# A change to a kernel

A Trainium2 kernel in raw Bass. Each change is traced through the code before it is run; then its result is given, and at the end why.

## The inputs

From the reference program:

~~~python
D_MODEL = 1024
BATCH = 1
SEQ = 1024
DEPTH = 2
GRID_W = 64
CTX_LEN = 256
HEAD_DIM = 64
BLOCK = 128
EPS = 1e-6
ROPE_BASE = 10000.0
DIFF_HEADS = 4
DIFF_V = 2 * HEAD_DIM
SWA_Q_HEADS = 8
SWA_KV_HEADS = 2
SWA_GROUP = SWA_Q_HEADS // SWA_KV_HEADS
WINDOW = 128
MLA_HEADS = 8
MLA_Q_LORA = 512
MLA_KV_LORA = 256
MLA_NOPE = 64
MLA_ROPE = 32
MLA_QK = MLA_NOPE + MLA_ROPE
MLA_V = 64
NA_HEADS = 8
NA_ROWS_MAX = 8
NA_COLS = 16
D_FF = 4 * D_MODEL
N_EVEN = (DEPTH + 1) // 2
N_ODD = DEPTH // 2
EVEN_SPLITS = (DIFF_HEADS * 2 * HEAD_DIM, DIFF_HEADS * 2 * HEAD_DIM, DIFF_HEADS * DIFF_V,
               SWA_Q_HEADS * HEAD_DIM, SWA_KV_HEADS * HEAD_DIM, SWA_KV_HEADS * HEAD_DIM)
ODD_SPLITS = (MLA_Q_LORA, MLA_KV_LORA, MLA_ROPE,
              NA_HEADS * HEAD_DIM, NA_HEADS * HEAD_DIM, NA_HEADS * HEAD_DIM)
EVEN_IN = sum(EVEN_SPLITS)
ODD_IN = sum(ODD_SPLITS)
MIX_OUT = DIFF_HEADS * DIFF_V + SWA_Q_HEADS * HEAD_DIM
kernel_name = 'hybrid_diffusion_prefix_trunk'
~~~

The reference program's inputs, by name, type and shape:

~~~text
x: float32 [1, 1024, 1024]
c: float32 [1, 1024]
ctx: float32 [1, 256, 1024]
c_ctx: float32 [1024]
ada_w: float32 [2, 1024, 6144]
ada_b: float32 [2, 6144]
norm1_g: float32 [2, 1024]
norm2_g: float32 [2, 1024]
w_out: float32 [2, 1024, 1024]
mlp_w1: float32 [2, 1024, 4096]
mlp_w2: float32 [2, 4096, 1024]
ev_w_in: float32 [1, 1024, 2304]
diff_q_g: float32 [1, 64]
diff_k_g: float32 [1, 64]
diff_lam: float32 [1, 4, 64]
diff_subln_g: float32 [1, 128]
swa_q_g: float32 [1, 64]
swa_k_g: float32 [1, 64]
swa_sink: float32 [1, 8]
od_w_in: float32 [1, 1024, 2336]
mla_qa_g: float32 [1, 512]
mla_kva_g: float32 [1, 256]
mla_wq_up: float32 [1, 512, 768]
mla_wkv_up: float32 [1, 256, 1024]
mla_q_g: float32 [1, 96]
mla_k_g: float32 [1, 96]
na_q_g: float32 [1, 64]
na_k_g: float32 [1, 64]
na_rpb: float32 [1, 8, 15, 31]
~~~

## The kernel

This version passes the check below. Parts that the changes do not touch are left out, as marked.

~~~python
from collections import namedtuple
from contextlib import ExitStack, contextmanager
import math
import numpy as np
import concourse.bass as bass
from concourse import mybir
ALU = mybir.AluOpType
ACT = mybir.ActivationFunctionType
AX = mybir.AxisListType
F32 = mybir.dt.float32
F32R = mybir.dt.float32r
P = 128
D_MODEL = 1024
KT = D_MODEL // P
SEQ = 1024
CTX = 256
TOK = SEQ + CTX
NT = TOK // P
LT = SEQ // P
GRID_W = 64
HD = 64
EPS = 1e-6
MASKED = -2.0 ** 100
DIFF_HEADS = 4
LAM_INIT = 0.8 - 0.6 * math.exp(0.0)
# ... lines 26 to 31 stand in the diff
RPB_R, RPB_C = 2 * NA_ROWS - 1, 2 * NA_COLS - 1
PADW = 2 * GRID_W - 1
def f32(ap):
    return ap.bitcast(F32)
class Phases:
    def __init__(self, nc):
        self.nc, self.before = nc, None
    @contextmanager
    def phase(self, name, sems):
        st = ExitStack()
        s = namedtuple("Semaphores", sems)(*[st.enter_context(self.nc.semaphore(f"{name}_{n}")) for n in sems.split()])
        yield s
        if self.before is not None:
            self.before[0].close()
        self.before = (st, s)
    def clear_before(self, sp):
        if self.before is not None:
            for sem in self.before[1]:
                sp.sem_clear(sem)
    def end(self):
        with self.nc.Block() as block:
            @block.sync
            def _(sp):
# ... lines 55 to 60 left out
def shape_constants():
    out = {}
    def rope(rot):
        t = np.arange(SEQ, dtype=np.int32)
        row, col = (t // GRID_W).astype(np.float32), (t % GRID_W).astype(np.float32)
# ... lines 66 to 73 left out
        both = np.stack([cos, sin]).astype(np.float32)
# ... lines 75 to 79 left out
    before, after = np.where(c >= q, 0, MASKED), np.where(c <= q, 0, MASKED)
# ... lines 81 to 86 left out
    out["cmaskT"] = np.tile(col.T, (2, 2))
    first, last = np.zeros((2, P, P), np.float32)
# ... lines 89 to 93 left out
class Core:
    def __init__(self, nc, st, ins, out):
        self.nc, self.ins, self.out = nc, ins, out
        self.phases = Phases(nc)
        def sb(name, shape, dt=F32):
            return st.enter_context(nc.sbuf_tensor(name, shape, dt))
# ... lines 100 to 104 left out
        self.ones = sb("ones_sb", [P, P])
        self.identr = sb("identr_sb", [P, P], F32R)
        self.onesr = sb("onesr_sb", [P, P], F32R)
        self.eps = sb("eps_sb", [P, 1])
        self.ps = st.enter_context(nc.psum_tensor("ps", [P, 8, 512], F32))
# ... lines 110 to 121 left out
        self.bias = dram("rpb_bias", [GRID_W, NA_HEADS * RPB_R, GRID_W])
        self.biasT = dram("rpb_biasT", [GRID_W, RPB_R + 1, NA_HEADS, GRID_W])
def opening(k):
# ... lines 125 to 127 left out
    with k.phases.phase("open", names) as s, ExitStack() as st:
        def sb(name, shape, dt=F32):
            return st.enter_context(nc.sbuf_tensor(name, shape, dt))
        HALF = D_MODEL // 2
        HF = HALF // P
        N_HALVES = 6 * D_MODEL // HALF
        XB, WB = 4, 3
        rows = sb("rows", [48, P])
# ... lines 136 to 147 left out
        TB, CB, AB = 0, 4, 6
# ... lines 149 to 153 left out
        with nc.Block() as block:
            @block.sync
            def _(sp):
# ... lines 157 to 174 left out
            def _(pe):
# ... lines 176 to 221 left out
            def _(act):
# ... lines 223 to 254 left out
            def _(dve):
# ... lines 256 to 284 left out
                def modulation(n):
                    j, f0 = n // 2, (n % 2) * HF
                    dve.wait_ge(s.colT, n + 1)
                    part = k.ps[:, CB + n % 2, 0:2 * HF].rearrange("p (f a) -> p f a", a=2)
# ... lines 289 to 320 left out
def project(k, name, layer, w_in, col0, n_cols, units, keeps_h, sums_at=None):
# ... lines 322 to 334 left out
    RAW, LAG, MB, TB = 6, 2, 4, 4
    v_width = max(u.v for u in units)
# ... lines 337 to 341 left out
    with k.phases.phase(name, names) as s, ExitStack() as st:
        def sb(nm, shape, dt=F32):
            return st.enter_context(nc.sbuf_tensor(f"{name}_{nm}", shape, dt))
        wh, wl = sb("wh", [P, KT, n_cols], F32R), sb("wl", [P, KT, n_cols], F32R)
        raw = sb("wraw", [P, RAW, 512])
# ... lines 347 to 363 left out
        with nc.Block() as block:
            @block.sync
            def _(sp):
# ... lines 367 to 415 left out
            def _(pe):
# ... lines 417 to 454 left out
            def _(act):
                def modulate(t, tiles):
# ... lines 457 to 459 left out
                    for f in tiles:
                        a = nc.scalar.activation(h[:, f], h[:, f], ACT.Identity, scale=k.mods[:, layer, 1, f, w:w + 1],
                                                 bias=k.mods[:, layer, 0, f, w:w + 1])
# ... lines 463 to 489 left out
                def values(n):
                    u, x = units[jobs[n][1]], nth_value[n]
                    act.wait_ge(s.mm, n + 1)
                    if x >= 2:
                        act.wait_ge(vd[x % 2], 16 * (x // 2))
                    nc.scalar.copy(vst[:, x % 2, 0:u.v], k.ps[:, n % MB, u.heads * HD:u.heads * HD + u.v]).then_inc(s.vc, 1)
# ... lines 496 to 529 left out
            def _(dve):
# ... lines 531 to 539 left out
                def low_part(n):
                    H, x = units[jobs[n][1]].heads, nth_head[n]
                    dve.wait_ge(s.hi, x + 1)
                    nc.vector.tensor_tensor(qh[:, x % 2, 0:H, 1], y[:, x % 2, 0:H * HD].rearrange("p (h d) -> p h d", d=HD),
                                            f32(qh[:, x % 2, 0:H, 0]), ALU.subtract).then_inc(s.lo, 1)
# ... lines 545 to 607 left out
            def _(pool):
# ... lines 609 to 643 left out
        self.heads_gain, self.gain_scale, self.base, self.values = heads_gain, gain_scale, base, values
        self.width, self.up = rank + extra, w_up.shape[1]
def project_low_rank(k, name, layer, w_in, q, kv):
    nc = k.nc
    H, D, R = MLA_HEADS, MLA_QK, MLA_ROPE
# ... lines 649 to 656 left out
    RT = [x.rank // P for x in ranks]
# ... lines 658 to 660 left out
    RAW, LAG = 3, 2
    IB, LB, UB, TB = (0, 7), 1, 3, 5
    names = ("gains scaled ropec hl0 hl1 wr0 wr1 wr2 whi wlo mm sql rl rli low ah alo at atc up kr kq kb ka ku kc rk kx vc "
             "sqd red y root ri yn w u yf hi lo tr tc qd0 qd1 qd2 qd3 vd")
    with k.phases.phase(name, names) as s, ExitStack() as st:
        def sb(nm, shape, dt=F32):
            return st.enter_context(nc.sbuf_tensor(f"{name}_{nm}", shape, dt))
# ... lines 668 to 671 left out
        raw = sb("raw", [P, RAW, 1024])
# ... lines 673 to 695 left out
        with nc.Block() as block:
            @block.sync
            def _(sp):
# ... lines 699 to 742 left out
            def _(pe):
# ... lines 744 to 807 left out
            def _(act):
# ... lines 809 to 833 left out
                def stage_low(n):
# ... lines 835 to 837 left out
                    rt = RT[jobs[n][1]]
# ... lines 839 to 852 left out
                def roots(n):
                    act.wait_ge(s.red, n + 1)
                    bias = k.eps[:]
                    if n in nth_value:
                        v = nth_value[n]
                        act.wait_ge(s.kb, v + 1)
                        bias = kbias[:, v % 2:v % 2 + 1]
# ... lines 860 to 895 left out
            def _(dve):
                def cut(x):
                    r, f, up = slices[x]
                    dve.wait_ge(s.whi, x + 1)
                    hi, lo = (uh[r][:, f], ul[r][:, f]) if up else (wh[r][:, f], wl[r][:, f])
# ... lines 901 to 916 left out
                def low_part(n):
                    dve.wait_ge(s.hi, n + 1)
                    nc.vector.tensor_tensor(qh[:, n % 2, :, 1], y[:], f32(qh[:, n % 2, :, 0]), ALU.subtract).then_inc(s.lo, 1)
                def heads(n):
                    (t, r), me = jobs[n], n + 1
                    values = n in nth_value
# ... lines 923 to 929 left out
                    dve.wait_ge(s.ri, me)
                    nc.vector.tensor_tensor(y[:, :, 0:w], src, rs[:].unsqueeze(2).broadcast_to([P, H, w]), ALU.mult).then_inc(s.y, 1)
# ... lines 932 to 947 left out
                    for b in range(2):
                        nc.vector.tensor_tensor(v5(u_[:])[:, :, :, b], v5(rot)[:, :, :, 1 - b],
                                                sin[:, :, :, b].broadcast_to([P, H, 2, R // 4]), ALU.mult).then_inc(s.u, 1)
                    dve.wait_ge(s.u, 2 * x + 2)
                    nc.vector.tensor_tensor(rot, rot, rope[:, 0, t].unsqueeze(1).broadcast_to([P, H, R]), ALU.mult).then_inc(s.w, 1)
                    dve.wait_ge(s.w, x + 1)
                    nc.vector.tensor_tensor(rot, rot, u_[:], ALU.add).then_inc(s.yf, 1)
# ... lines 955 to 971 left out
            def _(pool):
# ... lines 973 to 975 left out
                for n in value_jobs:
# ... lines 977 to 979 left out
                    if v:
                        pool.wait_ge(s.rk, v)
                    nc.gpsimd.tensor_tensor(a, kr[:, v % 2], gain[1][:, MLA_NOPE:D], ALU.mult).then_inc(s.ka, 1)
                    pool.wait_ge(s.ka, v + 1)
                    for b in range(2):
                        nc.gpsimd.tensor_tensor(v4(u)[:, :, b], v4(a)[:, :, 1 - b], v4(rope[:, 1, t])[:, :, b], ALU.mult).then_inc(s.ku, 1)
                    pool.wait_ge(s.ku, 2 * v + 2)
                    nc.gpsimd.tensor_tensor(a, a, rope[:, 0, t], ALU.mult).then_inc(s.kc, 1)
                    pool.wait_ge(s.kc, v + 1)
                    if v:
                        pool.wait_ge(s.kx, v)
                    nc.gpsimd.tensor_tensor(done, a, u, ALU.add).then_inc(s.rk, 1)
class BiasSpread:
    NAMES = "zero rows rowsR wide wideR turned bias"
    HR = NA_HEADS * RPB_R
    def __init__(self, k, rpb):
        self.k, self.rpb = k, rpb
    def tiles(self, sb):
        self.rows, self.rowsR = sb("pad_rows", [self.HR, PADW + 1]), sb("pad_rowsR", [self.HR, PADW + 1])
        self.wide = sb("pad_wide", [self.HR, GRID_W * (PADW + 1)])
# ... lines 1000 to 1017 stand in the diff
        sp.dma_start(self.rows[:, mid:mid + RPB_C], self.rpb.rearrange("h r c -> (h r) c")).then_inc(s.rows, 16)
        for r in range(RPB_R):
            at = (RPB_R - 1 - r) * NA_HEADS
            sp.dma_start(self.rowsR[at:at + NA_HEADS, mid:mid + RPB_C], self.rpb[:, r]).then_inc(s.rowsR, 16)
        sp.wait_ge(s.wide, 1)
        sp.dma_start(self.k.bias.rearrange("c r k -> r c k"), self.falling()).then_inc(s.bias, 16)
    def last_store(self, s, sp):
        sp.wait_ge(s.turned, 1)
        sp.dma_start(self.k.biasT[:, 0:RPB_R].rearrange("k r h c -> (r h) k c"), self.turned[:]).then_inc(s.bias, 16)
class Piece:
    def __init__(self, q, runs, masks=(), bias=None):
        self.q, self.masks, self.bias = q, masks, bias
        self.tiles, self.mm, col = [], [], 0
        for key, n in runs:
            for c in range(0, n, P):
                self.tiles.append(((key + c) // P, min(P, n - c)))
            while n:
                m = min(n, 512 - col % 512)
                if self.mm and self.mm[-1][0] + self.mm[-1][2] == col and self.mm[-1][1] + self.mm[-1][2] == key and col % 512:
                    self.mm[-1] = (self.mm[-1][0], self.mm[-1][1], self.mm[-1][2] + m)
                else:
                    self.mm.append((col, key, m))
                col, key, n = col + m, key + m, n - m
        self.width = col
def window_pieces():
    out = []
    for q in range(LT):
        lo, hi = max(0, q - 1), min(LT, q + 2)
        masks = ([(0, CTX)] if q > 0 else []) + ([(1, CTX + (q + 1 - lo) * P)] if q < LT - 1 else [])
        out.append(Piece(q, [(SEQ, CTX), (lo * P, (hi - lo) * P)], masks=masks))
    return out + [Piece(q, [(SEQ, CTX)]) for q in range(LT, NT)]
def neighbour_pieces():
    out = []
    for q in range(LT):
        rows = [min(max(r - NA_ROWS // 2, 0), 2 * LT - NA_ROWS) for r in (2 * q, 2 * q + 1)]
        n = rows[1] - rows[0] + NA_ROWS
        n += n % 2
        out.append(Piece(q, [(SEQ, CTX), (rows[0] * GRID_W, n * GRID_W)],
                         bias=(rows[0] - 2 * q + NA_ROWS - 1, n, rows[1] > rows[0])))
# ... lines 1057 to 1063 left out
class Step:
    def __init__(self, block, key, q, n, first, last):
        self.block, self.key, self.q, self.n, self.first, self.last = block, key, q, n, first, last
def steps_of_head(pieces):
    seen = [[t for t, _ in u.tiles] for u in pieces]
    out, blocks = [], []
    for b, q0 in enumerate(range(0, len(pieces), 4)):
        tiles = range(q0, min(q0 + 4, len(pieces)))
        blocks.append((q0, len(tiles)))
        for key in [LT] + list(range(LT)) + list(range(LT + 1, NT)):
            qs = [q for q in tiles if key in seen[q]]
            if qs:
                assert qs == list(range(qs[0], qs[-1] + 1))
                out.append(Step(b, key, qs[0], len(qs), key == LT, key == NT - 1))
    return out, blocks
def attend(k, name, pieces, heads, load_head, parts, v_width, mix, mix_col, sink=None, bias=None, beside=None):
    nc = k.nc
    NQ = len(pieces)
    PAIRS = heads // 2
    BANK = 512
# ... lines 1084 to 1095 stand in the diff
    place = [V] * NU
# ... lines 1097 to 1120 stand in the diff
        top, rowsum = sb("top", [P, 2]), sb("ls", [P, 4])
        o_sb = sb("o", [P, 2, NQ, v_width])
        if sink is not None:
            sinkm, esink = sb("sinkm", [P, BLOCKS, 4]), sb("es", [P, BLOCKS, 4])
            wmask, wband = sb("wm", [P, 2, P], F32R), sb("wb", [P, 3, P], F32R)
            sinks = sb("sinks", [P, heads])
        if bias is not None:
            BR, ND = 2 * NA_ROWS - 2, NA_ROWS - 1
            raw, rawT = sb("br", [P, 2, BR, GRID_W]), sb("brT", [P, 2, ND, P])
            b_sb, bT = sb("b", [P, 2, BR, GRID_W], F32R), sb("bT", [P, 2, 2, ND, P], F32R)
            cmask, cmaskT = sb("cm", [P, GRID_W]), sb("cmT", [P, P])
            rmask = sb("rm", [P, 4, P], F32R)
        mtab = sb("mtab", [P, 5, P]) if sink is not None or bias is not None else None
        tables = 3 if sink is not None or bias is not None else 0
        if beside is not None:
            beside.tiles(sb)
        def rough_scores():
            return k.ps[:, 0:RB].rearrange("p b c -> p (b c)")
        def scores(x):
            return k.ps[:, RB + x % SB]
        def nth(i, x):
            return i * V + x + 1
        def unit_nth(i, u):
            return i * NU + u + 1
        def block_nth(i, b):
            return i * BLOCKS + b + 1
# ... lines 1147 to 1160 left out
        def added(p, t):
            out = []
            if t.key < LT and sink is not None:
                e = t.q - t.key + 1
                out.append((t.q, t.n, wband[:, e:e + t.n].rearrange("p e q -> p (e q)")))
            if t.key < LT and bias is not None:
                e = t.q - t.key + ND // 2
                for part in range(2):
                    out.append((t.q, t.n, bT[:, p, part, e:e + t.n].rearrange("p e q -> p (e q)")))
                for q in range(t.q, t.q + t.n):
                    if pieces[q].bias[2] and abs(t.key - q) == 2:
                        out.append((q, 1, rmask[:, 2 if t.key < q else 3]))
            return out
        with nc.Block() as block:
            @block.sync
            def _(sp):
                k.phases.clear_before(sp)
                if sink is not None:
                    sp.dma_start(mtab[:, 0:2], k.ins["wmask"]).then_inc(s.tab, 16)
                    sp.dma_start(mtab[:, 2:5], k.ins["wband"]).then_inc(s.tab, 16)
                    sp.dma_start(sinks[:], sink.unsqueeze(0).broadcast_to([P, heads])).then_inc(s.tab, 16)
                if bias is not None:
                    sp.dma_start(cmask[:], k.ins["cmask"]).then_inc(s.tab, 16)
                    sp.dma_start(cmaskT[:], k.ins["cmaskT"]).then_inc(s.tab, 16)
                    sp.dma_start(mtab[:, 0:4], k.ins["rmask"]).then_inc(s.tab, 16)
                def fetch(i, p, free):
                    if bias is not None:
                        if free:
                            wait_then_store(sp, s.bp, (i - 1) * 2 + p + 1, s.mk)
# ... lines 1190 to 1196 stand in the diff
                        fetch(0, 1, False)
                        if beside is not None:
                            beside.loads(s, sp)
                    for p in range(2):
                        if not last:
                            fetch(i + 1, p, True)
                        wait_then_store(sp, s.o, i * BLOCKS + (p + 1) * NB, s.mk)
                        dst = mix.rearrange("(t p) d -> p t d", p=P)[:, 0:NQ, bass.ds((i * 2 + p) * v_width + mix_col, v_width)]
                        sp.dma_start(dst, o_sb[:, p]).then_inc(s.st0 if p == 0 else s.st1, 16)
                    if first and beside is not None:
                        beside.last_store(s, sp)
                walk(sp, PAIRS, pair)
                if beside is not None:
                    sp.wait_ge(s.bias, 32)
                sp.wait_ge(s.st0, 16 * PAIRS)
                sp.wait_ge(s.st1, 16 * PAIRS)
            @block.tensor
# ... lines 1214 to 1219 stand in the diff
                    if u % NQ == 0:
                        pe.wait_ge(s.ld0 if p == 0 else s.ld1, i * 16 * loads + 16 * loads)
                        if bias is not None:
                            pe.wait_ge(s.bp, i * 2 + p + 1)
                    if free:
# ... lines 1225 to 1262 stand in the diff
                        pe.wait_ge(s.o, block_nth(i, b - 1))
                    for j in range(head_blocks[b % NB][1]):
                        mm = pe.transpose(k.ps[:, TB, j * P:j * P + v_width + 1], oT_sb[:, b % 2, j * P:(j + 1) * P],
                                          k.ident[0:v_width + 1, 0:v_width + 1])
                    mm.then_inc(s.oT, 1)
                def pair(i, first, last):
                    for x in range(V):
                        if first and x == 0:
# ... lines 1271 to 1292 stand in the diff
                    nc.scalar.activation(esink[:, b, 0:n], sinkm[:, b, 0:n], ACT.Exp).then_inc(s.es, 1)
                def exps(i, x, first):
                    t = head_steps[x % NS]
# ... lines 1296 to 1302 stand in the diff
                        act.wait_ge(s.oT, block_nth(i, b - 2))
                    n = head_blocks[b % NB][1] * P
                    nc.scalar.copy(oT_sb[:, b % 2, 0:n], k.ps[0:v_width + 1, OB, 0:n]).then_inc(s.ocp, 1)
                def pair(i, first, last):
# ... lines 1307 to 1322 stand in the diff
                    nc.vector.tensor_copy(wmask[:], mtab[:, 0:2]).then_inc(s.rt, 1)
# ... lines 1324 to 1345 stand in the diff
                        nc.vector.tensor_reduce(top[:, u % 2:u % 2 + 1], here, AX.X, ALU.max).then_inc(s.top, 1)
                        dve.wait_ge(s.top, unit_nth(i, u))
                        nc.vector.tensor_scalar(m, top[:, u % 2:u % 2 + 1], sinks[:, bass.ds(i * 2 + p, 1)], -1.0,
                                                ALU.max, ALU.mult).then_inc(s.nm, 1)
                        dve.wait_ge(s.nm, unit_nth(i, u))
                    else:
# ... lines 1352 to 1358 stand in the diff
                        if not first:
                            dve.wait_ge(s.es, block_nth(i - 1, b))
                        nc.vector.tensor_scalar(sinkm[:, b, 0:n], f32(negmax[:, b, 0:n]), sinks[:, bass.ds(i * 2 + p, 1)], None,
                                                ALU.add).then_inc(s.sm, 1)
                def result(i, b, first):
                    p, (q0, n) = b // NB, head_blocks[b % NB]
                    me = block_nth(i, b)
                    turned = k.ps[:, TB].rearrange("p (j c) -> p j c", c=P)[:, 0:n]
                    dve.wait_ge(s.oT, me)
                    total = turned[:, :, v_width]
                    if sink is not None:
                        dve.wait_ge(s.es, me)
                        nc.vector.tensor_tensor(rowsum[:, 0:n], total, esink[:, b, 0:n], ALU.add).then_inc(s.ls, 1)
                        dve.wait_ge(s.ls, me)
                        total = rowsum[:, 0:n]
                    nc.vector.reciprocal(rowsum[:, 0:n], total).then_inc(s.ri, 1)
                    dve.wait_ge(s.ri, me)
                    if not first and b % NB == 0:
# ... lines 1377 to 1396 stand in the diff
                if beside is not None:
                    beside.on_gpsimd(s, pool)
def stacked_loader(qk, q_base, k_index, v_dram, v_index, v_width, n_q):
# ... lines 1400 to 1423 stand in the diff
    def load(sp, i, p, place, placeT, sem):
        first_row = (i * 2 + p) * RPB_R + 1
        for q in range(2):
            sp.dma_start(place[q * GRID_W:(q + 1) * GRID_W],
                         k.bias[:, bass.ds(first_row - q, 2 * NA_ROWS - 2)]).then_inc(sem, 16)
            for key in range(2):
                first = 1 + q - key
                rows = k.biasT[:, first:first + 2 * NA_ROWS - 2].rearrange("k (d two) h c -> k d two h c", two=2)[:, :, 0]
                sp.dma_start(placeT[key * GRID_W:(key + 1) * GRID_W, :, q * GRID_W:(q + 1) * GRID_W],
                             rows[:, :, bass.ds(i * 2 + p, 1)].squeeze(2)).then_inc(sem, 16)
    return load
def attend_diff(k, name, ins):
    nc = k.nc
    pieces = [Piece(q, [(0, TOK)]) for q in range(LT)] + [Piece(q, [(SEQ, CTX)]) for q in range(LT, NT)]
    NQ, V, PAIRS, DV = NT, 2 * NT, DIFF_HEADS // 2, 2 * HD
    names = "ld0 ld1 lam lp lr le l1 nl S mx ex r1 c mix T ev pv r0 o st0 st1"
    with k.phases.phase(name, names) as s, ExitStack() as st:
        def sb(nm, shape, dt=F32):
            return st.enter_context(nc.sbuf_tensor(f"{name}_{nm}", shape, dt))
        q_sb = sb("q", [P, 2, 2, TOK], F32R)
        k_sb = sb("k", [P, 2, 2, 2, TOK], F32R)
        v_sb = sb("v", [P, 2, NT, DV])
        e_sb = sb("e", [P, 3, 2, TOK])
        pt_sb = sb("pt", [P, 2, NT, P])
        negmax = sb("nm", [P, 2, 2])
        rowsum = sb("ls", [P, 4, 2])
        r1, coef, r0 = sb("r1", [P, 2]), sb("c", [P, 2]), sb("r0", [P, 2])
        o_sb = sb("o", [P, 2, NQ, DV])
        lam4, lprod, lsum, nlam = sb("lam4", [P, 4, HD]), sb("lprod", [P, 2, HD]), sb("lsum", [P, 2]), sb("nlam", [P, 1])
        TB, OB = 6, 7
        def scores(b):
            return k.ps[:, 3 * b:3 * b + 3].rearrange("p b c -> p (b c)")
        def nth(i, v):
            return i * V + v + 1
# ... lines 1458 to 1468 left out
        with nc.Block() as block:
            @block.sync
            def _(sp):
                k.phases.clear_before(sp)
                sp.dma_start(lam4[:], ins["diff_lam"][0].unsqueeze(0).broadcast_to([P, 4, HD])).then_inc(s.lam, 16)
                def fetch(i, p):
                    sem = s.ld0 if p == 0 else s.ld1
                    hd = i * 2 + p
                    for m in range(2):
                        sp.dma_start(f32(q_sb[:, p, m]), k.qkA[hd * 2 + m]).then_inc(sem, 16)
                        for part in range(2):
                            for half in range(2):
                                sp.dma_start(f32(k_sb[half * HD:(half + 1) * HD, p, m, part]),
                                             k.qkA[8 + hd * 2 + m, part * HD:(part + 1) * HD]).then_inc(sem, 16)
                    sp.dma_start(v_sb[:, p], k.vA.rearrange("(t p) d -> p t d", p=P)[:, :, hd * DV:(hd + 1) * DV]).then_inc(sem, 16)
                fetch(0, 0)
                fetch(0, 1)
                for i in range(PAIRS):
                    for p in range(2):
                        sp.wait_ge(s.o, i * V + (p + 1) * NQ)
# ... lines 1489 to 1491 left out
                        sp.dma_start(dst, o_sb[:, p]).then_inc(s.st0 if p == 0 else s.st1, 16)
# ... lines 1493 to 1495 left out
            def _(pe):
# ... lines 1497 to 1517 left out
                def values(i, v, c):
                    u = pieces[v % NQ]
                    nt = len(u.tiles)
                    pe.wait_ge(s.ev, turn_nth(i, v, c))
                    if c == 0 and (i or v):
                        pe.wait_ge(s.o, nth(i, v - 1))
                    for x in range(4 * c, min(4 * c + 4, nt)):
                        mm = pe.matmul(k.ps[:, OB, 0:DV], pt_sb[:, v % 2, x], v_sb[:, v // NQ, u.tiles[x][0]],
                                       start=(x == 0), stop=(x == nt - 1))
                    if c == turns(v) - 1:
                        mm.then_inc(s.pv, 1)
# ... lines 1529 to 1544 left out
            def _(act):
# ... lines 1546 to 1556 left out
                def evacuate(i, v, c):
# ... lines 1558 to 1560 left out
                    lo, hi = 4 * c, min(4 * c + 4, len(pieces[v % NQ].tiles))
# ... lines 1562 to 1577 left out
            def _(dve):
# ... lines 1579 to 1633 left out
def layer_end(k, name, layer, n_tok, parts, w_out, w1, w2, subln=None, following=None):
# ... lines 1635 to 1637 left out
    SB = len(chunks)
    C, F, U = FF // FFC, FFC // P, FFC // P + KT
    NP, NU = len(parts), len(parts) * KT
# ... lines 1641 to 1643 left out
    AB = A_COLS // P
    RB = 4
# ... lines 1646 to 1658 left out
    with k.phases.phase(name, names) as s, ExitStack() as st:
        def sb(nm, shape, dt=F32):
            return st.enter_context(nc.sbuf_tensor(f"{name}_{nm}", shape, dt))
# ... lines 1662 to 1664 left out
        rows = nc.alloc_sbuf_tensor_at(f"{name}_rows", [P, RB, D_MODEL], F32, offset=at)
        plain = nc.alloc_sbuf_tensor_at(f"{name}_plain", [P, F, n_tok], F32, offset=at + F * n_tok * 4)
        assert at + 2 * F * n_tok * 4 == nc.sbuf_base and RB * D_MODEL <= F * n_tok
        raw = sb("raw", [P, 2, KT, P])
# ... lines 1669 to 1679 left out
        top = at - 2 * KT * n_tok * 4
# ... lines 1681 to 1689 left out
        def nth(c, e):
            return NU + c * U + e + 1
        def x_nth(c, n):
            return NU + c * KT + n + 1
        def places(e):
# ... lines 1695 to 1697 left out
        def turned(t):
# ... lines 1699 to 1701 left out
        with nc.Block() as block:
            @block.sync
            def _(sp):
# ... lines 1705 to 1749 left out
            def _(pe):
# ... lines 1751 to 1865 left out
            def _(act):
# ... lines 1867 to 1892 left out
                def modulate(p, f):
# ... lines 1894 to 1896 left out
                    nc.scalar.activation(here, here, ACT.Identity, scale=k.mods[:, layer, 4, f, m:m + 1],
                                         bias=k.mods[:, layer, 3, f, m:m + 1]).then_inc(s.fm, 1)
                    act.wait_ge(s.fm, p * KT + f + 1)
                    nc.scalar.copy(hh[:, f, c0:c0 + w], here).then_inc(s.hh, 1)
                def cut(c, e, first):
                    wh, _, nf = places(e)
# ... lines 1903 to 1968 left out
            def _(dve):
# ... lines 1970 to 2013 left out
                def split(p, f):
# ... lines 2015 to 2088 left out
                def modulation_part(c, f, first):
# ... lines 2090 to 2096 left out
                    for w in range(2):
                        if f == 0:
                            part = nc.vector.tensor_scalar(a_acc[:, w], a_raw, k.sil2[:, f, w:w + 1], None, ALU.mult)
# ... lines 2100 to 2176 left out
~~~

## The check

Each version is built for the chip and then run in the instruction-level simulator with its race detector on. The run must end, and the outputs must be finite and agree with the reference within bounds. A version can fail by a data race, a semaphore race, a deadlock, NaN or inf, wrong values, a read of memory that it has not written, or a refusal by the build. The simulator fills memory that was never written with NaN and refuses most reads of bytes that still belong to an earlier tile.

## Change 1, to the kernel above

~~~diff
--- before.py
+++ after.py
@@ -26,6 +26,7 @@
 FF = 4 * D_MODEL
 FFC = 512
 NEXT_BANK = 5
+SLICE = 4
 MLA_HEADS, MLA_QK, MLA_NOPE, MLA_ROPE, MLA_V = 8, 96, 64, 32, 64
 MLA_QL, MLA_KVL = 512, 256
 NA_HEADS, NA_COLS, NA_ROWS = 8, 16, 8
@@ -1000,18 +1001,22 @@
         self.turned = sb("pad_turned", [self.HR, GRID_W, GRID_W])
     def falling(self):
         return self.wide[:, GRID_W - 1:GRID_W - 1 + GRID_W * PADW].rearrange("r (c j) -> r c j", c=GRID_W)[:, :, :GRID_W]
+    def in_slices(self, copy):
+        for c in range(0, GRID_W, SLICE):
+            last = copy(slice(c, c + SLICE))
+        return last
     def on_gpsimd(self, s, pool):
         nc = self.k.nc
         copies = self.wide[:].rearrange("r (c j) -> r c j", c=GRID_W)
         nc.gpsimd.memset(self.rows[:], 0.0).then_inc(s.zero, 1)
         nc.gpsimd.memset(self.rowsR[:], 0.0).then_inc(s.zero, 1)
         pool.wait_ge(s.rows, 16)
-        nc.gpsimd.tensor_copy(copies, self.rows[:].unsqueeze(1).to_broadcast([self.HR, GRID_W, PADW + 1])).then_inc(s.wide, 1)
+        self.in_slices(lambda c: nc.gpsimd.tensor_copy(copies[:, c], self.rows[:].unsqueeze(1).to_broadcast([self.HR, SLICE, PADW + 1]))).then_inc(s.wide, 1)
         pool.wait_ge(s.rowsR, 16 * RPB_R)
         pool.wait_ge(s.bias, 16)
-        nc.gpsimd.tensor_copy(copies, self.rowsR[:].unsqueeze(1).to_broadcast([self.HR, GRID_W, PADW + 1])).then_inc(s.wideR, 1)
+        self.in_slices(lambda c: nc.gpsimd.tensor_copy(copies[:, c], self.rowsR[:].unsqueeze(1).to_broadcast([self.HR, SLICE, PADW + 1]))).then_inc(s.wideR, 1)
         pool.wait_ge(s.wideR, 1)
-        nc.gpsimd.tensor_copy(self.turned[:], self.falling().rearrange("r c j -> r j c")).then_inc(s.turned, 1)
+        self.in_slices(lambda c: nc.gpsimd.tensor_copy(self.turned[:, :, c], self.falling()[:, c].rearrange("r c j -> r j c"))).then_inc(s.turned, 1)
     def loads(self, s, sp):
         sp.wait_ge(s.zero, 2)
         mid = (PADW - RPB_C) // 2
@@ -1084,12 +1089,13 @@
     head_steps, head_blocks = steps_of_head(pieces)
     NS, NB = len(head_steps), len(head_blocks)
     V, NU, BLOCKS = 2 * NS, 2 * NQ, 2 * NB
-    PT = 4
+    split = parts == "three"
+    PT, LAG = 4, 3 if split else 2
     assert V % PT == 0
     wide = max(p.width for p in pieces)
     RB = -(-wide // BANK)
-    SB = 2 if RB == 3 else 4
-    OB, TB = 6, 7
+    SB = 5 - RB
+    EB, OB, TB = 5, 6, 7
     loads = load_head(None, None, None, None, None, None)
     last_step = [max(x for x in range(V) if (x // NS) * NB + head_steps[x % NS].block == b) for b in range(BLOCKS)]
     first_step = [0] + [x + 1 for x in last_step[:-1]]
@@ -1097,24 +1103,38 @@
     for u in 2 * list(reversed(range(NU))):
         b = (u // NQ) * NB + u % NQ // 4
         following = place[u + 1] if u + 1 < NU else place[0] + V
-        place[u] = min(first_step[b] - 2, following - max(1, NS // NQ))
+        place[u] = min(first_step[b] - 3, following - max(1, NS // NQ))
     def maxima_at(x):
         return [(n, u) for n in range(2) for u in range(NU) if place[u] + n * V == x]
+    def bank_free_after(x):
+        return x - SB if x >= SB else max(y for y in range(V) if y % SB == x) - V
+    def extremes_at(x):
+        return [(n, b) for n in range(2) for b in range(BLOCKS) if first_step[b] - 1 + n * V == x]
+    def biases_at(x):
+        return [(n, p, y) for n in range(2) for p in range(2) for y in range(4) if place[p * NQ] - 7 + y + n * V == x]
     def blocks_at(x, later):
         return [(n, b) for n in range(2) for b in range(BLOCKS) if last_step[b] + later == x + n * V]
     def after(later):
         return [b for b in range(BLOCKS) if last_step[b] + later >= V]
-    names = "ld0 ld1 st0 st1 tab rt vone R top nm sm dg S ex pv ocp oT es ls ri o mk bl0 bl1 bh bp"
+    names = "ld0 ld1 st0 st1 tab rt vone kone vh vl R top nm sm dg xp row S pf ex lo pv ocp oT es ls ri o mk bl0 bl1 bh bp"
     if beside is not None:
         names += " " + beside.NAMES
     with k.phases.phase(name, names) as s, ExitStack() as st:
         def sb(nm, shape, dt=F32):
             return st.enter_context(nc.sbuf_tensor(f"{name}_{nm}", shape, dt))
-        rows = MLA_QK if parts == "three" else P
-        q_sb = sb("q", [rows, 2, 2 if parts == "three" else 1, TOK], F32R)
-        k_sb = sb("k", [rows, 2, 2, TOK], F32R)
+        D = MLA_QK if split else HD
+        if split:
+            q_sb, k_sb = sb("q", [D + 1, 2, 2, TOK], F32R), sb("k", [D + 1, 2, 2, TOK], F32R)
+            q_top, k_top = q_sb[:, :, 0], k_sb[:, :, 0]
+        else:
+            q_sb, k_sb = sb("q", [2 * D, 2, 1, TOK], F32R), sb("k", [2 * D, 2, 1, TOK], F32R)
+            q_ext, k_ext = sb("qe", [D + 1, 2, TOK], F32R), sb("ke", [D + 1, 2, TOK], F32R)
+            q_top, k_top = q_ext[:], k_ext[:]
         v_sb = sb("v", [P, 2, NT, v_width + 1])
         pt_sb = sb("pt", [P, PT, BANK])
+        if split:
+            vh, vl = sb("vh", [P, 2, NT, v_width + 1], F32R), sb("vl", [P, 2, NT, v_width + 1], F32R)
+            ph, pl = sb("ph", [P, PT, BANK], F32R), sb("pl", [P, PT, BANK], F32R)
         diag = sb("diag", [P, BLOCKS, 4, P], F32R)
         negmax = sb("nm", [P, BLOCKS, 4], F32R if sink is not None else F32)
         oT_sb = sb("oT", [v_width + 1, 2, BANK])
@@ -1190,7 +1210,8 @@
                         bias(sp, i, p, raw[:, p], rawT[:, p], s.bl0 if p == 0 else s.bl1)
                     if free:
                         wait_then_store(sp, s.pv, (i - 1) * V + (p + 1) * NS, s.mk)
-                    load_head(sp, i, p, (q_sb[:, p], k_sb[:, p], v_sb[:, p, :, 0:v_width]), None, s.ld0 if p == 0 else s.ld1)
+                    more = (None, None) if split else (q_top[0:D, p], k_top[0:D, p])
+                    load_head(sp, i, p, (q_sb[:, p], k_sb[:, p], v_sb[:, p, :, 0:v_width], *more), None, s.ld0 if p == 0 else s.ld1)
                 def pair(i, first, last):
                     if first:
                         fetch(0, 0, False)
@@ -1214,6 +1235,7 @@
             def _(pe):
                 if tables:
                     pe.wait_ge(s.rt, 1 if sink is None else 2)
+                pe.wait_ge(s.kone, 1)
                 pe.wait_ge(s.vone, 1)
                 def rough(i, u, free):
                     p, piece = u // NQ, pieces[u % NQ]
@@ -1225,38 +1247,53 @@
                         pe.wait_ge(s.top, unit_nth(i, u - 1))
                     for c, key, n in piece.mm:
                         more = [m for m in rough_added(p, piece) if c <= m[0] < c + n]
-                        mm = pe.matmul(rough_scores()[:, c:c + n], q_sb[:, p, 0, piece.q * P:(piece.q + 1) * P],
-                                       k_sb[:, p, 0, key:key + n], start=True, stop=not more)
+                        r = D if split else 2 * D
+                        mm = pe.matmul(rough_scores()[:, c:c + n], q_sb[0:r, p, 0, piece.q * P:(piece.q + 1) * P],
+                                       k_sb[0:r, p, 0, key:key + n], start=True, stop=not more)
                         for y, (col, w, addend) in enumerate(more):
                             mm = pe.matmul(rough_scores()[:, col:col + w], k.identr[:], addend, start=False, stop=(y == len(more) - 1))
                     mm.then_inc(s.R, 1)
+                def extreme(i, b, free):
+                    p, (q0, n) = b // NB, head_blocks[b % NB]
+                    pe.wait_ge(s.dg, unit_nth(i, p * NQ + q0 + n - 1))
+                    if free:
+                        pe.wait_ge(s.row, block_nth(i, b - 1))
+                    pe.matmul(k.ps[:, EB, 0:n * P], k.onesr[:], diag[:, b, 0:n].rearrange("p e q -> p (e q)"),
+                              start=True, stop=True).then_inc(s.xp, 1)
                 def score(i, x, first):
                     p, t = x // NS, head_steps[x % NS]
                     b = p * NB + t.block
-                    q0, nq = head_blocks[t.block]
+                    keys, qs = slice(t.key * P, (t.key + 1) * P), slice(t.q * P, (t.q + t.n) * P)
                     out = scores(x)[:, 0:t.n * P]
-                    prods = ((0, 0), (1, 0), (0, 1)) if parts == "three" else ((0, 0), (1, 0))
+                    prods = ((1, 0), (0, 1)) if split else ((0, 0),)
+                    r = D if split else 2 * D
                     if not (first and x < SB):
-                        pe.wait_ge(s.ex, nth(i, x - SB))
+                        pe.wait_ge(s.ex, nth(i, bank_free_after(x)))
                     for y, (kp, qp) in enumerate(prods):
-                        pe.matmul(out, k_sb[:, p, kp, t.key * P:(t.key + 1) * P], q_sb[:, p, qp, t.q * P:(t.q + t.n) * P],
-                                  start=(y == 0), stop=False)
+                        pe.matmul(out, k_sb[0:r, p, kp, keys], q_sb[0:r, p, qp, qs], start=(y == 0), stop=False)
                     for q, n, addend in added(p, t):
                         pe.matmul(scores(x)[:, (q - t.q) * P:(q - t.q + n) * P], k.identr[:], addend, start=False, stop=False)
                     if t.first:
-                        pe.wait_ge(s.dg, unit_nth(i, p * NQ + q0 + nq - 1))
-                    pe.matmul(out, k.onesr[:], diag[:, b, t.q - q0:t.q - q0 + t.n].rearrange("p e q -> p (e q)"),
-                              start=False, stop=True).then_inc(s.S, 1)
+                        pe.wait_ge(s.row, block_nth(i, b))
+                    pe.matmul(out, k_top[:, p, keys], q_top[:, p, qs], start=False, stop=True).then_inc(s.S, 1)
                 def values(i, x, first):
                     x = x % V
                     p, t = x // NS, head_steps[x % NS]
                     b = p * NB + t.block
                     q0 = head_blocks[t.block][0]
-                    pe.wait_ge(s.ex, nth(i, x))
+                    if split:
+                        pe.wait_ge(s.lo, nth(i, x))
+                        if x % NS == 0:
+                            pe.wait_ge(s.vl, i * 2 + p + 1)
+                    else:
+                        pe.wait_ge(s.ex, nth(i, x))
                     if t.first and not (first and b == 0):
                         pe.wait_ge(s.ocp, block_nth(i, b - 1))
-                    pe.matmul(k.ps[0:v_width + 1, OB, (t.q - q0) * P:(t.q - q0 + t.n) * P], v_sb[:, p, t.key],
-                              pt_sb[:, x % PT, 0:t.n * P], start=t.first, stop=t.last).then_inc(s.pv, 1)
+                    prods = ((vh, ph), (vl, ph), (vh, pl)) if split else ((v_sb, pt_sb),)
+                    for y, (v, e) in enumerate(prods):
+                        mm = pe.matmul(k.ps[0:v_width + 1, OB, (t.q - q0) * P:(t.q - q0 + t.n) * P], v[:, p, t.key],
+                                       e[:, x % PT, 0:t.n * P], start=(t.first and y == 0), stop=(t.last and y == len(prods) - 1))
+                    mm.then_inc(s.pv, 1)
                 def turn(i, b, first):
                     pe.wait_ge(s.ocp, block_nth(i, b))
                     if not (first and b == 0):
@@ -1271,22 +1308,37 @@
                             for u in range(NU):
                                 if place[u] < 0:
                                     rough(0, u, u > 0)
+                            extreme(0, 0, False)
                         score(i, x, first)
                         for n, u in maxima_at(x):
                             if not (last and n):
                                 rough(i + n, u, True)
-                        for n, b in blocks_at(x, 3):
+                        for n, b in extremes_at(x):
+                            if not (last and n):
+                                extreme(i + n, b, True)
+                        for n, b in blocks_at(x, LAG + 1):
                             if not (first and n):
                                 turn(i - n, b, first)
-                        if not (first and x < 2):
-                            values(i - 1 if x < 2 else i, x - 2, first)
+                        if not (first and x < LAG):
+                            values(i - 1 if x < LAG else i, x - LAG, first)
                 walk(pe, PAIRS, pair)
-                values(PAIRS - 1, V - 2, False)
-                values(PAIRS - 1, V - 1, False)
-                for b in after(3):
+                for x in range(V - LAG, V):
+                    values(PAIRS - 1, x, False)
+                for b in after(LAG + 1):
                     turn(PAIRS - 1, b, False)
             @block.scalar
             def _(act):
+                if split:
+                    act.wait_ge(s.vone, 1)
+                def extreme_row(i, b, free):
+                    p, (q0, n) = b // NB, head_blocks[b % NB]
+                    act.wait_ge(s.xp, block_nth(i, b))
+                    if free:
+                        act.wait_ge(s.S, nth(i - 1, last_step[b]))
+                    nc.scalar.copy(q_top[D:D + 1, p, q0 * P:(q0 + n) * P], k.ps[D:D + 1, EB, 0:n * P]).then_inc(s.row, 1)
+                def values_high(i, p):
+                    act.wait_ge(s.ld0 if p == 0 else s.ld1, i * 16 * loads + 16 * loads)
+                    nc.scalar.copy(vh[:, p], v_sb[:, p]).then_inc(s.vh, 1)
                 def sink_exp(i, b):
                     act.wait_ge(s.sm, block_nth(i, b))
                     n = head_blocks[b % NB][1]
@@ -1296,7 +1348,11 @@
                     act.wait_ge(s.S, nth(i, x))
                     if not (first and x < PT):
                         act.wait_ge(s.pv, nth(i, x - PT))
-                    nc.scalar.activation(pt_sb[:, x % PT, 0:t.n * P], scores(x)[:, 0:t.n * P], ACT.Exp).then_inc(s.ex, 1)
+                    if split:
+                        nc.scalar.activation(pt_sb[:, x % PT, 0:t.n * P], scores(x)[:, 0:t.n * P], ACT.Exp).then_inc(s.pf, 1)
+                        nc.scalar.activation(ph[:, x % PT, 0:t.n * P], scores(x)[:, 0:t.n * P], ACT.Exp).then_inc(s.ex, 1)
+                    else:
+                        nc.scalar.activation(pt_sb[:, x % PT, 0:t.n * P], scores(x)[:, 0:t.n * P], ACT.Exp).then_inc(s.ex, 1)
                 def take_sums(i, b, first):
                     act.wait_ge(s.pv, nth(i, last_step[b]))
                     if not (first and b < 2):
@@ -1307,16 +1363,24 @@
                     for x in range(V):
                         if sink is not None and x in first_step:
                             sink_exp(i, first_step.index(x))
+                        if first and x == 0:
+                            extreme_row(0, 0, False)
                         exps(i, x, first)
-                        for n, b in blocks_at(x, 2):
+                        for n, b in extremes_at(x):
+                            if not (last and n):
+                                extreme_row(i + n, b, n or not first)
+                        if split and x % NS == 0:
+                            values_high(i, x // NS)
+                        for n, b in blocks_at(x, LAG):
                             if not (first and n):
                                 take_sums(i - n, b, first and not n)
                 walk(act, PAIRS, pair)
-                for b in after(2):
+                for b in after(LAG):
                     take_sums(PAIRS - 1, b, False)
             @block.vector
             def _(dve):
                 nc.vector.memset(v_sb[:, :, :, v_width:], 1.0).then_inc(s.vone, 1)
+                nc.vector.tensor_copy(k_top[D:D + 1], k.ones[D:D + 1, 0:1].unsqueeze(2).broadcast_to([1, 2, TOK])).then_inc(s.kone, 1)
                 if tables:
                     dve.wait_ge(s.tab, 16 * tables)
                 if sink is not None:
@@ -1324,22 +1388,24 @@
                     nc.vector.tensor_copy(wband[:], mtab[:, 2:5]).then_inc(s.rt, 1)
                 if bias is not None:
                     nc.vector.tensor_copy(rmask[:], mtab[:, 0:4]).then_inc(s.rt, 1)
-                def head_bias(i, p, free):
-                    dve.wait_ge(s.bl0 if p == 0 else s.bl1, i * 6 * 16 + 6 * 16)
-                    if free:
-                        dve.wait_ge(s.S, nth(i - 1, (p + 1) * NS - 1))
-                    nc.vector.tensor_tensor(b_sb[:, p], raw[:, p], cmask[:].unsqueeze(1).broadcast_to([P, BR, GRID_W]), ALU.add)
-                    nc.vector.tensor_tensor(rawT[:, p], rawT[:, p], cmaskT[:].unsqueeze(1).broadcast_to([P, ND, P]),
-                                            ALU.add).then_inc(s.bh, 1)
-                    dve.wait_ge(s.bh, i * 4 + 2 * p + 1)
-                    nc.vector.tensor_copy(bT[:, p, 0], rawT[:, p]).then_inc(s.bh, 1)
-                    dve.wait_ge(s.bh, i * 4 + 2 * p + 2)
-                    nc.vector.tensor_tensor(bT[:, p, 1], rawT[:, p], f32(bT[:, p, 0]), ALU.subtract).then_inc(s.bp, 1)
+                def head_bias(i, p, y, free):
+                    if y == 0:
+                        dve.wait_ge(s.bl0 if p == 0 else s.bl1, i * 6 * 16 + 6 * 16)
+                        if free:
+                            dve.wait_ge(s.S, nth(i - 1, (p + 1) * NS - 1))
+                        nc.vector.tensor_tensor(b_sb[:, p], raw[:, p], cmask[:].unsqueeze(1).broadcast_to([P, BR, GRID_W]), ALU.add)
+                    elif y == 1:
+                        nc.vector.tensor_tensor(rawT[:, p], rawT[:, p], cmaskT[:].unsqueeze(1).broadcast_to([P, ND, P]),
+                                                ALU.add).then_inc(s.bh, 1)
+                    elif y == 2:
+                        dve.wait_ge(s.bh, i * 4 + 2 * p + 1)
+                        nc.vector.tensor_copy(bT[:, p, 0], rawT[:, p]).then_inc(s.bh, 1)
+                    else:
+                        dve.wait_ge(s.bh, i * 4 + 2 * p + 2)
+                        nc.vector.tensor_tensor(bT[:, p, 1], rawT[:, p], f32(bT[:, p, 0]), ALU.subtract).then_inc(s.bp, 1)
                 def maximum(i, u, first):
                     p, q = u // NQ, u % NQ
                     b, j = p * NB + q // 4, q % 4
-                    if bias is not None and q == 0:
-                        head_bias(i, p, not first)
                     dve.wait_ge(s.R, unit_nth(i, u))
                     here, m = rough_scores()[:, 0:pieces[q].width], negmax[:, b, j:j + 1]
                     if sink is not None:
@@ -1352,7 +1418,7 @@
                         nc.vector.tensor_reduce(m, here, AX.X, ALU.max, negate=True).then_inc(s.top, 1)
                         dve.wait_ge(s.top, unit_nth(i, u))
                     if not first:
-                        dve.wait_ge(s.S, nth(i - 1, last_step[b]))
+                        dve.wait_ge(s.xp, block_nth(i - 1, b))
                     nc.vector.tensor_scalar(diag[:, b, j], k.ident[:], f32(m), None, ALU.mult).then_inc(s.dg, 1)
                     n = head_blocks[b % NB][1]
                     if sink is not None and j == n - 1:
@@ -1377,20 +1443,39 @@
                         dve.wait_ge(s.st0 if p == 0 else s.st1, i * 16)
                     nc.vector.tensor_tensor(o_sb[:, p, q0:q0 + n], turned[:, :, 0:v_width],
                                             rowsum[:, 0:n].unsqueeze(2).broadcast_to([P, n, v_width]), ALU.mult).then_inc(s.o, 1)
+                def values_low(i, p):
+                    dve.wait_ge(s.vh, i * 2 + p + 1)
+                    nc.vector.tensor_tensor(vl[:, p], v_sb[:, p], f32(vh[:, p]), ALU.subtract).then_inc(s.vl, 1)
+                def low_part(i, x):
+                    x = x % V
+                    n = head_steps[x % NS].n * P
+                    dve.wait_ge(s.ex, nth(i, x))
+                    nc.vector.tensor_tensor(pl[:, x % PT, 0:n], pt_sb[:, x % PT, 0:n], f32(ph[:, x % PT, 0:n]), ALU.subtract).then_inc(s.lo, 1)
                 def pair(i, first, last):
                     for x in range(V):
                         if first and x == 0:
+                            for y in range(4 if bias is not None else 0):
+                                head_bias(0, 0, y, False)
                             for u in range(NU):
                                 if place[u] < 0:
                                     maximum(0, u, True)
+                        if split and not (first and x == 0):
+                            low_part(i - 1 if x == 0 else i, x - 1)
+                        if split and x % NS == 1:
+                            values_low(i, x // NS)
+                        for n, p, y in biases_at(x) if bias is not None else ():
+                            if not (last and n):
+                                head_bias(i + n, p, y, n or not first)
                         for n, u in maxima_at(x):
                             if not (last and n):
                                 maximum(i + n, u, first and not n)
-                        for n, b in blocks_at(x, 3):
+                        for n, b in blocks_at(x, LAG + 1):
                             if not (first and n):
                                 result(i - n, b, first)
                 walk(dve, PAIRS, pair)
-                for b in after(3):
+                if split:
+                    low_part(PAIRS - 1, V - 1)
+                for b in after(LAG + 1):
                     result(PAIRS - 1, b, False)
             @block.gpsimd
             def _(pool):
@@ -1400,24 +1485,25 @@
     def load(sp, i, p, places, _, sem):
         if sp is None:
             return 6
-        q_sb, k_sb, v_sb = places
+        q_sb, k_sb, v_sb, q_top, k_top = places
         h, kh, vh = i * 2 + p, k_index(i, p), v_index(i, p)
         one = lambda x: qk[bass.ds(x, 1)].squeeze(0)
         sp.dma_start(f32(q_sb[:, 0, 0:n_q]), one(h + q_base)[:, 0:n_q]).then_inc(sem, 16)
-        for part in range(2):
-            for half in range(2):
-                sp.dma_start(f32(k_sb[half * HD:(half + 1) * HD, part]), one(kh)[part * HD:(part + 1) * HD]).then_inc(sem, 16)
+        for half in range(2):
+            sp.dma_start(f32(k_sb[half * HD:(half + 1) * HD, 0]), one(kh)[0:HD]).then_inc(sem, 16)
+        sp.dma_start(f32(q_top[:, 0:n_q]), one(h + q_base)[0:HD, 0:n_q]).then_inc(sem, 16)
+        sp.dma_start(f32(k_top), one(kh)[HD:2 * HD]).then_inc(sem, 16)
         sp.dma_start(v_sb, v_dram.rearrange("(t p) d -> p t d", p=P)[:, :, bass.ds(vh * v_width, v_width)]).then_inc(sem, 16)
     return load
 def parts_loader(k):
     def load(sp, i, p, places, _, sem):
         if sp is None:
             return 3
-        q_sb, k_sb, v_sb = places
+        q_sb, k_sb, v_sb, _, _ = places
         h = i * 2 + p
         one = lambda x: k.qkC[bass.ds(x, 1)].squeeze(0).rearrange("a r q -> r a q")
-        sp.dma_start(f32(q_sb[:, :, 0:SEQ]), one(h)[:, :, 0:SEQ]).then_inc(sem, 16)
-        sp.dma_start(f32(k_sb), one(h + MLA_HEADS)).then_inc(sem, 16)
+        sp.dma_start(f32(q_sb[0:MLA_QK, :, 0:SEQ]), one(h)[:, :, 0:SEQ]).then_inc(sem, 16)
+        sp.dma_start(f32(k_sb[0:MLA_QK]), one(h + MLA_HEADS)).then_inc(sem, 16)
         sp.dma_start(v_sb, k.vC.rearrange("(t p) d -> p t d", p=P)[:, :, bass.ds(h * MLA_V, MLA_V)]).then_inc(sem, 16)
     return load
 def bias_loader(k):
~~~

### Trace

1. Hunks in order.
- `SLICE = 4`; gpsimd copies of `wide` and `turned` are cut into 16 slices, with the increment on the last.
- In `attend`: `split`; `LAG` 3 or 2; `SB = 5 - RB`; bank `EB = 5`; places three steps early; new schedules; semaphores `kone vh vl xp row pf lo`.
- Buffers: `q_sb`/`k_sb` get row D when split, otherwise `q_ext`/`k_ext`. `vh vl ph pl` are new.
- PE: `extreme`, a score through `k_top`/`q_top`, and three value products. ACT: `extreme_row`, `values_high`, a second Exp.
- DVE: `kone`, `head_bias` in four parts, `values_low`, `low_part`, and the diag wait on `xp`.
- Loaders: five places.

2. Slices. `copies[:, c]` is [120, 4, 128] and matches `[self.HR, SLICE, PADW + 1]`. `turned[:, :, c]` is [120, 64, 4], matching the rearranged `falling()[:, c]`. Does the last slice's increment cover the first fifteen? The Trainium skill's GPSIMD page says each core starts N+1 only after its share of N, and completion needs all eight cores, so it does. Overwriting `wide` still follows `pool.wait_ge(s.bias, 16)`, and the read in `turned` follows `wideR`.

3. Shapes and loads. The stacked loader issues 1+2+1+1+1 = 6 DMAs and returns 6; the parts loader issues 3. `q_top[0:D, p]` is [64, TOK], fed by rows 0:64 (high q); `k_top` takes rows 64:128 (low k). The score is therefore k_hi·(q_hi+q_lo) + k_lo·q_hi. Only k_lo·q_lo is dropped, which is second order. Split gives (1,0), (0,1), then (0,0) through the tops: the same three products as before.

4. Row D. Partition 64 or 96 is the start on both sides of each copy. `k_top[D:D+1]` is filled with ones for both p and all TOK, and PE waits `kone`. The q row is written per block, and the first score of a block waits `s.row`. Other steps of the block read the same columns. DMAs touch only partitions below D. When split, the rough matmul takes `0:r` with r = D, so it never reads row D; otherwise that row is in `q_ext`/`k_ext`, which the rough matmul does not read. ones·diag sums one nonzero F32R value with zeros, so its copy into F32R loses nothing.

5. Window schedule. Blocks have 7, 7, 2 steps, so NS=16, V=32, BLOCKS=6, NU=20. `first_step` = 0,7,14,16,23,30. Places: u0..3 = -6..-3; u4..7 = 1..4; u8,9 = 8,9; u10..13 = 10..13; u14..17 = 17..20. First u19 gets 27, later than u0+32 = 26: is the order broken? The second pass gives min(27, 25) = 25 and u18 = 24, so the order is monotone. `extreme` runs at 6, 13, 15, 22, 29 and 31 (next pair), each after its last unit (4, 9, 13, 20, 25, 29).

6. Score banks. Window width 640 gives RB=2, SB=3, banks 2..4. V%3=2, so does reuse across pairs go wrong? `bank_free_after`: x=0 → y=30 → -2; x=1 → -1; x=2 → -3. Each names the last user of that bank. Split has RB=3, SB=2, V=40: x=0 → -2, x=1 → -1. The `ex` increment sits on the second Exp, so both reads are over.

7. Bank 5. `extreme(i,b)` waits `row` for b-1, and for b=0 of the next pair that count is i*BLOCKS, the previous pair's last. ACT reads after `xp`. Overwriting the q row waits `S` at `last_step[b]` of the previous pair, including n=1, where i+1 is passed. Diag is overwritten only after `xp` of the previous pair, its sole reader.

8. Neighbour bias. Key tiles per q are 0-3, 0-3, 0-4, 1-5, 2-6, 3-7, 4-7, 4-7. Each block has 8 steps, so NS=16, V=32, gap 2. Places: u15..u12 = 21,19,17,15; u11..u8 = 13,11,9,7; u7..u4 = 5,3,1,-1; u3..u0 = -3,-5,-7,-9. `place[8] - 7` = 0: head 1's parts fall at x=0..3, so none goes negative and is missed in the first pair. Head 0 of the next pair is at 16..19; its rough is at 23. For pair 0 it is explicit in the prologue. `bh` counts 4i+2p+1 and +2 match.

9. Are bias waits live? `head_bias(i+1,0,0)` at x=16 waits `S` at step 15, already issued by PE. `bl0` for i+1 is fetched at the start of pair i on SP, after the last `o` of pair i-1, which DVE produces at x=2. `bl1` for pair i was fetched midway through pair i-1, before its `pv` wait. Both arrive. Part 0 has no increment, but part 3's `bp` follows it on the strict-FIFO Vector queue (the Trainium skill's PSUM page calls these queues strict FIFO).

10. Split pipeline, V=40, LAG=3. x=4: ACT `exps(4)` waits `pv` of 0; PE issues `values(0)` at iteration 3; this waits `lo` of 0 (DVE iteration 1) and `vl` 1 (DVE iteration 1, after ACT's `values_high` at iteration 0). A middle trip x=20 has `values(16)` at PE 19 and `low_part(16)` at DVE 17. Last trips: DVE at x=0 does `low_part(i-1, -1)`, index 39; after the walk it does 39, then PE finishes 37, 38, 39. No cycle.

11. Split slots. `pl` slot x%4 is rewritten after `ex(x)`, which ACT issued after `pv(x-4)`. `pt_sb` is read by DVE under `ex` only, with `pf` never waited on. Does that leave the first Exp unordered? Both Exps are on ScalarE's strict-FIFO queue, and `ex` belongs to the later one. Overwriting `pt_sb` follows `lo` → `pv`. `vh` is rewritten after `ld` of the new pair, which SP issued after the old head's `pv`; `vl` follows through `vh`.

12. Block ends. Split b0 ends at 9: `values(9)` at PE 12, `take_sums` at ACT 12, `turn` at PE 13, `values(10)` after it with `ocp` met, `result` at DVE 13. Last block: 39+3 gives x=2 of the next pair, or the tail. In values only `t.first and y == 0` starts, and key 8 covers all columns of the block.

13. Space. Split adds 2*5200 + 2*8192 bytes, about 26 KiB, onto roughly 70 KiB plus 49 KiB if `beside` is there. Non-split adds 10 KiB net. Both look clear of 208 KiB. F32R stationary operands with 65 columns are new; the Trainium skill does not forbid this width.

14. Weighing. No fault was found. The riskiest new accesses are the per-block q row, closed by `pe.wait_ge(s.row, block_nth(i, b))` and the `S` wait in `extreme_row`, and the neighbour bias at x=0, closed by `place[8]` = 7. Remaining doubt lies in builder rules for 65-column F32R weights and in unseen lines. The forecast is a pass.

Verdict before the run: it passes the check (chance of passing: 80 in 100).

### Result

The version passed the check. It also gave the right result on a Trainium2 chip.

## Why change 1 passed

A near version failed with a data race:

~~~text
PsumBankConflict: PSUM bank conflict (core 0): PE WRITE(ps) and the earlier Activation READ(ps) both use PSUM bank 2, partitions 0-31, and nothing orders them: the earlier instruction is Activation instruction #391 and engine PE is only synchronized with Activation instructions through #389.
Prior Instruction I-5538 : ACT Activation wait:S[ab_pv]>=27 out=[dt.float32@ab_pt_set+1024:[[2048, 128], [1, 256]]] in=[dt.float32@ps_set+1024:[[4096, 128], [1, 256]], 0, 1, 0] func=ActivationFunctionType.Exp  update:S[ab_ex]++1
[cut]
~~~

From that version to this one:

~~~diff
--- before.py
+++ after.py
@@ -1107,8 +1107,10 @@
     def maxima_at(x):
         return [(n, u) for n in range(2) for u in range(NU) if place[u] + n * V == x]
+    def bank_free_after(x):
+        return x - SB if x >= SB else max(y for y in range(V) if y % SB == x) - V
     def extremes_at(x):
         return [(n, b) for n in range(2) for b in range(BLOCKS) if first_step[b] - 1 + n * V == x]
     def biases_at(x):
-        return [(n, p, y) for n in range(2) for p in range(2) for y in range(4) if place[p * NQ] - 8 + y + n * V == x]
+        return [(n, p, y) for n in range(2) for p in range(2) for y in range(4) if place[p * NQ] - 7 + y + n * V == x]
     def blocks_at(x, later):
         return [(n, b) for n in range(2) for b in range(BLOCKS) if last_step[b] + later == x + n * V]
@@ -1267,5 +1269,5 @@
                     r = D if split else 2 * D
                     if not (first and x < SB):
-                        pe.wait_ge(s.ex, nth(i, x - SB))
+                        pe.wait_ge(s.ex, nth(i, bank_free_after(x)))
                     for y, (kp, qp) in enumerate(prods):
                         pe.matmul(out, k_sb[0:r, p, kp, keys], q_sb[0:r, p, qp, qs], start=(y == 0), stop=False)
~~~

The riskiest place is reuse of the score banks across pairs. `SB = 5 - RB` gives 3 for the window call, and V=32 is no multiple of 3. Step 30 is thus the last user of bank 2 (30 % 3 = 0), which step 0 of the next pair rewrites. `bank_free_after(0)` gives 30 - 32 = -2, so PE waits for `s.ex` at 31, the Exp of step 30.

The near version waited for `nth(i, x - SB)`: -3, count 30, only the Exp of step 29. Its message fits. `ab_pv>=27` is `nth(0, 30 - 4)`, `ps_set+1024` is bank 2, and 256 columns are the last block's two tiles. PE was likely synchronized through #389 by `s.row` of block 5, followed by the sink Exp and then #391. The next pair's `s.row` wait comes only before the last matmul of the score, too late for the first write.

The rule: when PE rewrites a PSUM bank in a quadrant that another engine read, the rewrite must be ordered after that last read, here by a wait on the reader's `s.ex` count. The message shows it, and the Trainium skill's PSUM page states the collision.

The old kernel had SB of 2 or 4 with `assert V % PT == 0`, so `x - SB` named the right step. The near version's `- 8` would also place head 1's first bias part at 7 - 8 = -1, outside pair 0, if the neighbour call has eight pieces (not run).

The trace in hindsight. The forecast was right. Step 6 decided it: it asked whether V % 3 = 2 breaks reuse and closed that with `bank_free_after`, giving -2, -1 and -3, which recount correctly. Step 8's `place[8]` = 7 also recounts, so `- 7` starts at x=0.

Step 14 ranks the q row and the bias above the bank reuse that the near version lost.

Step 8 rests on eight neighbour pieces and steps 10 to 12 on eight low-rank query tiles; those lines are left out. Step 13's space bound also lacks the unseen tensors. The pass settles the fit in memory and the 65-column F32R weights, on the chip as well.

To carry over. When a change sets the number of rotating PSUM banks and the rotation restarts each pair, check whether it divides the steps per pair. If not, recount, for the first steps of the next pair, which step last read each bank, and compare that with the semaphore value waited for.
